# A change to a kernel

A Trainium2 kernel in raw Bass for eight cores. Each change is traced through the code before it is run; then its result is given, and at the end why.

## The reference

~~~python
import jax, jax.numpy as jnp
from jax import lax
import numpy as np
D_MODEL = 2048
BATCH = 8
SEQ = 2048
DEPTH = 4
CHUNK = 64
QBLK = 128
EPS = 1e-6
A_HEADS = 8
A_NOPE = 128
A_ROPE = 64
A_VDIM = 128
A_QLORA = 512
A_KVLORA = 256
ROPE_THETA = 10000.0
B_HEADS = 8
B_HDIM = 128
B_PREV = 8
B_BAND = (B_PREV + 1) * CHUNK
REL_CLIP = 128
SG_WIDTH = D_MODEL
SG_GROUPS = 8
SG_LEN = 128
A_WIDTH = A_HEADS * A_VDIM
B_WIDTH = B_HEADS * B_HDIM
AB_WIDTH = A_WIDTH + B_WIDTH
AB_IN = A_QLORA + A_KVLORA + A_ROPE + 3 * B_WIDTH + AB_WIDTH
N_EVEN = (DEPTH + 1) // 2
N_ODD = DEPTH // 2
kernel_name = "hybrid_mla_bandattn_gmlp_sandwich_adaln"
def rmsnorm(x, g):
    xf = x.astype(jnp.float32)
    y = xf * lax.rsqrt(jnp.mean(xf * xf, axis=-1, keepdims=True) + EPS)
    return y.astype(x.dtype) * g
def layernorm(x, g, b):
    xf = x.astype(jnp.float32)
    mu = jnp.mean(xf, axis=-1, keepdims=True)
    var = jnp.mean(jnp.square(xf - mu), axis=-1, keepdims=True)
    return ((xf - mu) * lax.rsqrt(var + EPS)).astype(x.dtype) * g + b
def rope(x, pos):
    half = x.shape[-1] // 2
    freqs = ROPE_THETA ** (-jnp.arange(half, dtype=jnp.float32) / half)
    ang = pos[:, None] * freqs[None, :]
    cos = jnp.cos(ang)[:, None, :].astype(x.dtype)
    sin = jnp.sin(ang)[:, None, :].astype(x.dtype)
    x1, x2 = x[..., :half], x[..., half:]
    return jnp.concatenate([x1 * cos - x2 * sin, x1 * sin + x2 * cos], axis=-1)
def chunk_causal_attention(q, k, v):
    bsz, s_len, h, dk = q.shape
    nb = s_len // QBLK
    scale = dk ** -0.5
    qb = q.reshape(bsz, nb, QBLK, h, dk).swapaxes(0, 1)
    kchunk = jnp.arange(s_len) // CHUNK
    def one(args):
        qi, i = args
        s = jnp.einsum('bqhd,bkhd->bhqk', qi, k, preferred_element_type=jnp.float32) * scale
        qchunk = (i * QBLK + jnp.arange(QBLK)) // CHUNK
        mask = kchunk[None, :] <= qchunk[:, None]
        p = jax.nn.softmax(jnp.where(mask, s, -jnp.inf), axis=-1)
        return jnp.einsum('bhqk,bkhd->bqhd', p.astype(v.dtype), v)
    o = lax.map(one, (qb, jnp.arange(nb)))
    return o.swapaxes(0, 1).reshape(bsz, s_len, h, v.shape[-1])
def chunk_band_attention(q, k, v, rel_table):
    bsz, s_len, h, d = q.shape
    nc = s_len // CHUNK
    scale = d ** -0.5
    pad = ((0, 0), (B_PREV * CHUNK, 0), (0, 0), (0, 0))
    kp = jnp.pad(k, pad)
    vp = jnp.pad(v, pad)
    rel = (B_PREV * CHUNK + jnp.arange(CHUNK))[:, None] - jnp.arange(B_BAND)[None, :]
    bias = rel_table[:, jnp.clip(rel, -REL_CLIP, REL_CLIP) + REL_CLIP].astype(jnp.float32)
    def one(i):
        qi = lax.dynamic_slice_in_dim(q, i * CHUNK, CHUNK, axis=1)
        kb = lax.dynamic_slice_in_dim(kp, i * CHUNK, B_BAND, axis=1)
        vb = lax.dynamic_slice_in_dim(vp, i * CHUNK, B_BAND, axis=1)
        s = jnp.einsum('bqhd,bkhd->bhqk', qi, kb, preferred_element_type=jnp.float32) * scale + bias[None]
        valid = (i - B_PREV) * CHUNK + jnp.arange(B_BAND) >= 0
        p = jax.nn.softmax(jnp.where(valid[None, None, None, :], s, -jnp.inf), axis=-1)
        return jnp.einsum('bhqk,bkhd->bqhd', p.astype(vb.dtype), vb)
    o = lax.map(one, jnp.arange(nc))
    return o.swapaxes(0, 1).reshape(bsz, s_len, h, d)
def mla_band_mixer(h, w_in, g_q, w_uq, g_kv, w_ukv, rel_table, w_out, pos):
    bsz, s_len, _ = h.shape
    z = h @ w_in
    o1 = A_QLORA
    o2 = o1 + A_KVLORA
    o3 = o2 + A_ROPE
    o4 = o3 + B_WIDTH
    o5 = o4 + B_WIDTH
    o6 = o5 + B_WIDTH
    cq, ckv, kr, bq, bk, bv, gate = jnp.split(z, [o1, o2, o3, o4, o5, o6], axis=-1)
    q = (rmsnorm(cq, g_q) @ w_uq).reshape(bsz, s_len, A_HEADS, A_NOPE + A_ROPE)
    q = jnp.concatenate([q[..., :A_NOPE], rope(q[..., A_NOPE:], pos)], axis=-1)
    kv = (rmsnorm(ckv, g_kv) @ w_ukv).reshape(bsz, s_len, A_HEADS, A_NOPE + A_VDIM)
    kr = rope(kr[:, :, None, :], pos)
    k = jnp.concatenate([kv[..., :A_NOPE], jnp.broadcast_to(kr, (bsz, s_len, A_HEADS, A_ROPE))], axis=-1)
    oa = chunk_causal_attention(q, k, kv[..., A_NOPE:]).reshape(bsz, s_len, A_WIDTH)
    shp = (bsz, s_len, B_HEADS, B_HDIM)
    ob = chunk_band_attention(bq.reshape(shp), bk.reshape(shp), bv.reshape(shp), rel_table)
    ob = ob.reshape(bsz, s_len, B_WIDTH)
    y = jnp.concatenate([oa, ob], axis=-1) * jax.nn.silu(gate)
    return y @ w_out
def spatial_gating_mixer(h, w_in, ln_g, ln_b, w_s, b_s, w_out):
    bsz, s_len, _ = h.shape
    u, v, gate = jnp.split(h @ w_in, 3, axis=-1)
    v = layernorm(v, ln_g, ln_b)
    n = s_len // SG_LEN
    dg = SG_WIDTH // SG_GROUPS
    v = v.reshape(bsz, n, SG_LEN, SG_GROUPS, dg)
    cpos = jnp.arange(SG_LEN) // CHUNK
    mask = cpos[None, :] <= cpos[:, None]
    ws = jnp.where(mask[None], w_s, jnp.zeros((), w_s.dtype))
    sv = jnp.einsum('gij,bnjgd->bnigd', ws, v) + b_s.T[:, :, None]
    y = u * sv.reshape(bsz, s_len, SG_WIDTH) * jax.nn.silu(gate)
    return y @ w_out
def setup_inputs(seed: int = 0) -> dict:
    key = jax.random.key(seed)
    ks = jax.random.split(key, 20)
    f32 = jnp.float32
    nrm = lambda k, shp, s: jax.random.normal(k, shp, f32) * s
    return {
        "x": nrm(ks[0], (BATCH, SEQ, D_MODEL), 1.0),
        "c": nrm(ks[1], (BATCH, D_MODEL), 1.0),
        "w_mod": nrm(ks[2], (DEPTH, D_MODEL, 3 * D_MODEL), 0.5 * D_MODEL ** -0.5),
        "b_mod": nrm(ks[3], (DEPTH, 3 * D_MODEL), 0.01),
        "g_pre": 1.0 + nrm(ks[4], (DEPTH, D_MODEL), 0.05),
        "g_post": 1.0 + nrm(ks[5], (DEPTH, D_MODEL), 0.05),
        "ab_w_in": nrm(ks[6], (N_EVEN, D_MODEL, AB_IN), D_MODEL ** -0.5),
        "a_g_q": 1.0 + nrm(ks[7], (N_EVEN, A_QLORA), 0.05),
        "a_w_uq": nrm(ks[8], (N_EVEN, A_QLORA, A_HEADS * (A_NOPE + A_ROPE)), A_QLORA ** -0.5),
        "a_g_kv": 1.0 + nrm(ks[9], (N_EVEN, A_KVLORA), 0.05),
        "a_w_ukv": nrm(ks[10], (N_EVEN, A_KVLORA, A_HEADS * (A_NOPE + A_VDIM)), A_KVLORA ** -0.5),
        "b_rel_bias": nrm(ks[11], (N_EVEN, B_HEADS, 2 * REL_CLIP + 1), 0.5),
        "ab_w_out": nrm(ks[12], (N_EVEN, AB_WIDTH, D_MODEL), AB_WIDTH ** -0.5),
        "sg_w_in": nrm(ks[13], (N_ODD, D_MODEL, 3 * SG_WIDTH), D_MODEL ** -0.5),
        "sg_ln_g": 1.0 + nrm(ks[14], (N_ODD, SG_WIDTH), 0.05),
        "sg_ln_b": nrm(ks[15], (N_ODD, SG_WIDTH), 0.01),
        "sg_w_s": nrm(ks[16], (N_ODD, SG_GROUPS, SG_LEN, SG_LEN), 0.5 * SG_LEN ** -0.5),
        "sg_b_s": 1.0 + nrm(ks[17], (N_ODD, SG_GROUPS, SG_LEN), 0.05),
        "sg_w_out": nrm(ks[18], (N_ODD, SG_WIDTH, D_MODEL), SG_WIDTH ** -0.5),
    }
def reference(x, c, w_mod, b_mod, g_pre, g_post, ab_w_in, a_g_q, a_w_uq, a_g_kv, a_w_ukv,
              b_rel_bias, ab_w_out, sg_w_in, sg_ln_g, sg_ln_b, sg_w_s, sg_b_s, sg_w_out):
    pos = jnp.arange(x.shape[1], dtype=jnp.float32)
    cs = jax.nn.silu(c)
    for l in range(DEPTH):
        mod = cs @ w_mod[l] + b_mod[l]
        shift, scale, gate = jnp.split(mod[:, None, :], 3, axis=-1)
        h = rmsnorm(x, g_pre[l]) * (1 + scale) + shift
        i = l // 2
        if l % 2 == 0:
            y = mla_band_mixer(h, ab_w_in[i], a_g_q[i], a_w_uq[i], a_g_kv[i], a_w_ukv[i],
                               b_rel_bias[i], ab_w_out[i], pos)
        else:
            y = spatial_gating_mixer(h, sg_w_in[i], sg_ln_g[i], sg_ln_b[i], sg_w_s[i],
                                     sg_b_s[i], sg_w_out[i])
        x = x + gate * rmsnorm(y, g_post[l])
    return x
~~~

## The kernel

This version passes the check below. Parts that the changes do not touch are left out, as marked.

~~~python
import numpy as np
from contextlib import ExitStack
import concourse.bass as bass
import concourse.mybir as mybir
from concourse.bass_utils import run_bass_kernel_spmd
F32 = mybir.dt.float32
BF16 = mybir.dt.bfloat16
AF = mybir.ActivationFunctionType
ALU = mybir.AluOpType
S = 2048
D = 2048
DEPTH = 4
# ... lines 13 to 34 left out
class Prog:
# ... lines 36 to 74 left out
    def op(self, eng, fn, r=(), w=(), wp=(), sig=True, dma=False):
# ... lines 76 to 81 left out
        if eng != "pe":
            xs = [t for t in (*r, *w, *wp) if t.psum]
# ... lines 84 to 96 left out
        else:
            xs = ()
# ... lines 99 to 162 left out
    def emit(self, eng, e):
        seen = {}
        for waits, fn, inc in self.stream[eng]:
            for k, v in waits.items():
                if seen.get(k, 0) >= v:
                    continue
# ... lines 169 to 174 left out
def build(depth=DEPTH):
    Tok.ALL = []
    nc = bass.Bass("TRN2", target_bir_lowering=False)
    def din(name, shape, dt=F32):
        return nc.dram_tensor(name, list(shape), dt, kind="ExternalInput").ap()
    def dscr(name, shape, dt):
        return nc.dram_tensor(name, list(shape), dt).ap()
    x_in = din("x", [S, D])
    ccol = din("ccol", [128, 16])
    w_mod = din("w_mod", [4, D, 6144])
    b_mod = din("b_mod", [4, 6144])
    g_pre = din("g_pre", [4, D])
    g_post = din("g_post", [4, D])
    ab_w_in = din("ab_w_in", [2, D, 5952])
# ... lines 189 to 204 left out
    XS = [dscr("XA", [S, D], F32), dscr("XB", [S, D], F32)]
    MODROW = dscr("MODROW", [4, 3, D], F32)
    VR = dscr("VR", [S, D], F32)
    es = ExitStack()
    with es:
        def sb(name, shape, dt):
            return es.enter_context(nc.sbuf_tensor(name, list(shape), dt))
        RG = [sb("RG0", [128, 32800], BF16), sb("RG1", [128, 32800], BF16)]
        G = [RG[r][:, 0:32768].rearrange("p (k t) -> p k t", t=2048) for r in range(2)]
        W = sb("W", [128, 16384], BF16)
        R = sb("R", [128, 11 * 2048 + 32], BF16)
        PS = es.enter_context(nc.psum_tensor("PS", [128, 4096], F32))
# ... lines 217 to 221 left out
        ccol_t = sb("ccol_t", [128, 16], F32)
        P = Prog(nc, es)
        GT = [[[Tok("G%d_%d_%d" % (r, k, t)) for t in range(16)] for k in range(16)] for r in range(2)]
# ... lines 225 to 228 left out
        PS_t = [Tok("PS%d" % i, psum=True) for i in range(8)]
        c_t = Tok("consts")
# ... lines 231 to 233 left out
        X_t = {id(XS[0]): [Tok("XA%d" % i) for i in range(16)], id(XS[1]): [Tok("XB%d" % i) for i in range(16)],
               id(out): [Tok("out%d" % i) for i in range(16)], id(x_in): [Tok("xin%d" % i) for i in range(16)]}
        MR_t = [[Tok("MR%d_%d" % (l, k)) for k in range(3)] for l in range(4)]
        VR_t = [Tok("VR%d" % i) for i in range(16)]
        def gt(r, ks, ts_):
            return [GT[r][k][t] for k in ks for t in ts_]
        T16 = range(16)
        def Rb(a, n):
            x = 32 if a >= 24 else 0
            assert a >= 24 or a + n <= 24
            return R[:, a * 512 + x:(a + n) * 512 + x]
        def Rf(a, n):
            return Rb(a, n).bitcast(F32)
        def RT(a, n):
            ks = []
            for k in range(a, a + n):
                if 16 <= k < 24:
                    ks += V_t[(k - 16) * 1024 // 1032:((k - 15) * 1024 - 1) // 1032 + 1]
                else:
                    ks.append(Rt[k])
            return list(dict.fromkeys(ks))
        def Wb(a, n):
            return W[:, a * 512:(a + n) * 512]
        def Wf(a, n):
            return Wb(a, n).bitcast(F32)
        def WT(a, n):
            return Wt[a:a + n]
        def bank(b):
            return PS[:, b * 512:(b + 1) * 512]
        def mm(o, lhsT, rhs, start, stop, r, w, sig, skip=False):
            if skip:
                P.op("pe", lambda e: e.matmul(o, lhsT, rhs, start=start, stop=stop, skip_group_check=True), r=r, w=w, sig=sig)
            else:
                P.op("pe", lambda e: e.matmul(o, lhsT, rhs, start=start, stop=stop), r=r, w=w, sig=sig)
        def act(o, i, func, r, w=(), wp=(), bias=None, scale=None, accum=None):
            kw = {}
            if bias is not None:
                kw["bias"] = bias
            if scale is not None:
                kw["scale"] = scale
            if accum is not None:
                kw["accum_out"] = accum
            P.op("act", lambda e: e.activation(out=o, in_=i, func=func, **kw), r=r, w=w, wp=wp)
        def ts(eng, o, i, s1, s2, op0, op1, r, w=(), wp=()):
# ... lines 278 to 281 left out
        def stt(eng, o, i0, sc, i1, op0, op1, r, w=(), wp=()):
            P.op(eng, lambda e: e.scalar_tensor_tensor(o, i0, sc, i1, op0, op1), r=r, w=w, wp=wp)
        def tt(eng, o, i0, i1, op, r, w=(), wp=()):
            P.op(eng, lambda e: e.tensor_tensor(o, i0, i1, op), r=r, w=w, wp=wp)
        def cp(eng, o, i, r, w=(), wp=()):
            P.op(eng, lambda e: e.tensor_copy(o, i), r=r, w=w, wp=wp)
        def recip(o, i, r, w=(), wp=()):
            P.op("dve", lambda e: e.reciprocal(o, i), r=r, w=w, wp=wp)
        def mset(eng, o, val, w=(), wp=()):
            P.op(eng, lambda e: e.memset(o, val), w=w, wp=wp)
        def dma(q, o, i, r=(), w=(), wp=()):
            P.op(q, lambda e: e.dma_start(out=o, in_=i), r=r, w=w, wp=wp, dma=True)
        def dmaT(o, i, r=(), w=(), wp=()):
            P.op("sp", lambda e: e.dma_start_transpose(out=o, in_=i), r=r, w=w, wp=wp, dma=True)
        rr = {"bank": 0, "st": 0}
        def nb():
            b = rr["bank"] % 8
            rr["bank"] += 1
            return b
# ... lines 301 to 304 left out
        def tile(t):
            return slice(t * 128, (t + 1) * 128)
        def rstd_of(c, s_, n, k=0):
            act(st[:, c + k + 1:c + k + 2], st[:, c + k:c + k + 1], AF.Sqrt, r=s_, w=s_, bias=EPS, scale=1.0 / n)
            recip(st[:, c + k + 2:c + k + 3], st[:, c + k + 1:c + k + 2], r=s_, w=s_)
            return st[:, c + k + 2:c + k + 3]
        def wload(view, src, toks):
            dma("pool", view, src.rearrange("(k p) c -> p k c", p=128), w=toks)
        def strip_rows(v):
            return v.rearrange("(j c) -> j c", c=512).unsqueeze(1).to_broadcast([4, 32, 512])
        def mod_load(l, k, s, buf, toks):
            wload(buf.rearrange("p (k c) -> p k c", c=2048), w_mod[l, s * 256:(s + 1) * 256, k * 2048:(k + 1) * 2048], toks)
        def mod_mm(l, k, s, buf, toks, b, gtile, gtoks):
            if gtile is None and s == 0:
                dma("sp", acc[:], strip_rows(b_mod[l, k * 2048:(k + 1) * 2048]), w=[acc_t])
            if gtile is not None and s == 3:
                dma("sp", gtile, strip_rows(b_mod[l, k * 2048:(k + 1) * 2048]), w=gtoks)
            bv = buf.rearrange("p (k c) -> p k c", c=2048)
            for q in range(2):
                kc = 2 * s + q
                for j in range(4):
                    mm(bank(b)[32 * j:32 * j + 32, :], csrep[:, kc * 32:kc * 32 + 32], bv[:, q, j * 512:(j + 1) * 512], q == 0, q == 1,
                       r=toks + [c_t], w=[PS_t[b]], sig=(q == 1))
            if gtile is not None and s == 0:
                cp("dve", acc[:], bank(b), r=[PS_t[b]], w=[acc_t])
            else:
                tt("dve", acc[:], acc[:], bank(b), ALU.add, r=[PS_t[b], acc_t], w=[acc_t])
            if gtile is not None and s == 5:
                tt("dve", acc[:], acc[:], gtile, ALU.add, r=[acc_t] + gtoks, w=[acc_t])
                if k:
                    dma("sp", gtile, strip_rows(g_pre[l] if k == 1 else g_post[l]), w=gtoks)
            if s == 7:
                res, rest = (acc[:], [acc_t]) if gtile is None else (gtile, gtoks)
                if k == 1:
                    stt("dve", gtile, acc[:], 1.0, gtile, ALU.add, ALU.mult, r=[acc_t] + gtoks, w=gtoks)
                elif k == 2:
                    tt("dve", gtile, acc[:], gtile, ALU.mult, r=[acc_t] + gtoks, w=gtoks)
                elif gtile is not None:
                    cp("dve", gtile, acc[:], r=[acc_t], w=gtoks)
                dma("sp", MODROW[l, k].rearrange("(j c) -> j c", c=512), res[0:128:32, :], r=rest, w=[MR_t[l][k]])
        def rep_row(v):
            return v.unsqueeze(0).to_broadcast([128, v.shape[0]])
        def consts():
            dma("sp", ccol_t[:], ccol[:, :], wp=[c_t])
            dma("sp", crep_t[:], crep[:, :], wp=[c_t])
            act(ccol_t[:], ccol_t[:], AF.Silu, r=[c_t], w=[c_t])
            cp("dve", csrep[:].rearrange("p (k c) -> p k c", c=32), ccol_t[:].unsqueeze(2).to_broadcast([128, 16, 32]), r=[c_t], w=[c_t])
        A_KB, B_KB = 8, 16
        HT_ = [("R", 40), ("W", 24)]
        def b3(v):
            return v.rearrange("p (a b) -> p a b", b=256)
        def xbuf(t, hx):
            k = (t + 2) % 3
            if k == 2:
                return b3(Wf(16, 8)), WT(16, 8)
            if hx is None:
                return b3(Rf(24 + 8 * k, 8)), RT(24 + 8 * k, 8)
            return G[hx][:, 8 * k:8 * k + 8, 1024:1536].bitcast(F32), gt(hx, range(8 * k, 8 * k + 8), range(8, 12))
        def htbuf(t):
            k, a = HT_[t % 2]
            return (Rb(a, 4), RT(a, 4)) if k == "R" else (Wb(a, 4), WT(a, 4))
        def load_ab(l):
            dma("sp", Rf(A_KB, 8), rep_row(MODROW[l, 1]), r=[MR_t[l][1]], w=RT(A_KB, 8))
            dma("sp", Rf(B_KB, 8), rep_row(MODROW[l, 0]), r=[MR_t[l][0]], w=RT(B_KB, 8))
        def h_scale(x, xt, ht, htt):
            c, s_ = newst()
# ... lines 371 to 378 stand in the diff
            def loadx(t):
                x, xt = xbuf(t, hx)
                dma("sp", x, b3(Xcur[tile(t), :]), r=[X_t[id(Xcur)][t]], w=xt)
            def chain_a(t):
                bs = 4 * (t % 2)
                ps = PS[:, bs * 512:(bs + 4) * 512]
                pt = PS_t[bs:bs + 4]
                x, xt = xbuf(t, hx)
                c, s_ = newst()
                act(G[yr][:, :, tile(t)], ps.rearrange("p (k c) -> p k c", c=128), AF.Square, r=pt, w=s_ + gt(yr, T16, [t]), accum=st[:, c:c + 1])
                rs = rstd_of(c, s_, D)
                stt("dve", ps, ps, rs, Rf(0, 8), ALU.mult, ALU.mult, r=s_ + RT(0, 8), w=pt)
                tt("dve", x, x, b3(ps), ALU.add, r=pt + xt, w=xt)
                dma("sp", b3(Xnext[tile(t), :]), x, r=xt, w=[X_t[id(Xnext)][t]])
            def chain_b(t):
                x, xt = xbuf(t, hx)
                ht, htt = htbuf(t)
                h_scale(x, xt, ht, htt)
                h_shift(x, xt, ht, htt, yr, t)
            loadx(0)
            dma("sp", Rf(0, 8), rep_row(MODROW[l, 2]), r=[MR_t[l][2]], w=RT(0, 8))
            loadx(1)
            loadx(2)
            if not last:
                load_ab(l + 1)
            for t in range(16):
                bs = 4 * (t % 2)
                for cg in corder:
                    for n in range(begun.get(cg, 0) if begun and t == 0 else 0, 16):
                        out_mm(yr, wout, t, cg, n, ym)
                chain_a(t)
                if last:
                    if t + 3 < 16:
                        loadx(t + 3)
                else:
                    if t >= 1:
                        chain_b(t - 1)
                        if t + 2 < 16:
                            loadx(t + 2)
            if not last:
                chain_b(15)
        def out_mm(yr, wout, t, cg, n, ym):
            b = 4 * (t % 2) + cg
            wv, wt = wout(cg, n)
            mm(bank(b), G[yr][:, ym[n], tile(t)], wv, n == 0, n == 15, r=[GT[yr][ym[n]][t]] + wt, w=[PS_t[b]], sig=(n == 15))
        YC = [0, 1, 2, 3, 4, 5, 6, 8, 9, 7, 10, 11, 12, 13, 14, 15]
        def load_lowrank_rows(i):
            dma("sp", Wf(28, 2), rep_row(a_g_q[i]), w=WT(28, 2))
            dma("sp", Wf(30, 1), rep_row(a_g_kv[i]), w=WT(30, 1))
        def load_lowrank_rest(i):
            wload(Wb(0, 10).rearrange("p (k c) -> p k c", c=320), ab_w_in[i, :, 512:832], WT(0, 10))
            for kc in range(4):
                dma("pool", Wb(12 + kc, 1).rearrange("p (h c) -> p h c", c=64),
                    a_w_uq[i, kc * 128:(kc + 1) * 128, :].rearrange("p (h c) -> p h c", c=192)[:, :, 128:192], w=WT(12 + kc, 1))
        def cq_tile(t, hr, yr, wcq, wcqt, late=None):
            b = nb()
            for kc in range(16):
                mm(bank(b), G[hr][:, kc, tile(t)], wcq[:, kc, :], kc == 0, kc == 15, r=[GT[hr][kc][t]] + wcqt(kc), w=[PS_t[b]], sig=(kc == 15))
            k = t % 6
            ch, q = 1 + k // 2, k % 2
            sg = G[yr][:, ch, q * 512:(q + 1) * 512]
            sgt = gt(yr, [ch], range(4 * q, 4 * q + 4))
# ... lines 441 to 443 left out
            stt("dve", sg, bank(b), rs, Wf(28, 2), ALU.mult, ALU.mult, r=[PS_t[b]] + s_ + WT(28, 2), w=sgt)
            def put():
                dmaT(G[yr][:, 12:16, tile(t)], sg, r=sgt, w=gt(yr, range(12, 16), [t]))
# ... lines 447 to 450 left out
        def ckv_pass(hr, yr):
            Y = G[yr]
            RC, RS = Rf(0, 4), Rf(4, 4)
            SG = (12, 14, 20, 22)
            def stage(t):
                a = SG[t % 4]
                return Rb(a, 2), RT(a, 2)
            for t in range(4):
                sv, svt = stage(t)
                mset("dve", sv[:, 832:960], 0.0, w=svt)
            def swap(v):
                return v[:, ::-1, :]
            def ckv(t):
                b = nb()
                for kc in range(16):
                    mm(bank(b)[:, 0:320], G[hr][:, kc, tile(t)], Wb(0, 10)[:, kc * 320:(kc + 1) * 320], kc == 0, kc == 15,
                       r=[GT[hr][kc][t]] + WT(0, 10), w=[PS_t[b]], sig=(kc == 15))
                sv, svt = stage(t)
                c, s_ = newst()
                tmp, tmt = Rf(36 + t % 2, 1), RT(36 + t % 2, 1)
# ... lines 471 to 474 left out
                tt("dve", tmp[:, 0:64], kr, RC[:, cs], ALU.mult, r=[PS_t[b]] + RT(0, 4), w=tmt)
                tt("dve", tmp[:, 64:128].rearrange("p (a c) -> p a c", c=32), swap(kr.rearrange("p (a c) -> p a c", c=32)),
                   RS[:, cs].rearrange("p (a c) -> p a c", c=32), ALU.mult, r=[PS_t[b]] + RT(4, 4), wp=tmt)
                stt("dve", sv[:, 512:768], bank(b)[:, 0:256], rs, Wf(30, 1), ALU.mult, ALU.mult, r=[PS_t[b]] + s_ + WT(30, 1), wp=svt)
                both = sv[:, 768:1024].rearrange("p (a c) -> p a c", c=64)[:, 0:4:3, :]
                tt("pool", both, tmp[:, 0:64].unsqueeze(1).to_broadcast([128, 2, 64]), tmp[:, 64:128].unsqueeze(1).to_broadcast([128, 2, 64]), ALU.add,
                   r=tmt, wp=svt)
            def qr(t):
                b = nb()
                for kc in range(4):
                    mm(bank(b), Y[:, 12 + kc, tile(t)], Wb(12 + kc, 1), kc == 0, kc == 3, r=[GT[yr][12 + kc][t]] + WT(12 + kc, 1), w=[PS_t[b]], sig=(kc == 3))
                sv, svt = stage(t)
                a1, a2 = 28 + 2 * (t % 2), 32 + 2 * (t % 2)
                m1, m1t, m2, m2t = Rf(a1, 2), RT(a1, 2), Rf(a2, 2), RT(a2, 2)
                cs = slice(t * 64, (t + 1) * 64)
                pv = bank(b).rearrange("p (h c) -> p h c", c=64)
                tt("dve", m1.rearrange("p (h c) -> p h c", c=64), pv, RC[:, cs].unsqueeze(1).to_broadcast([128, 8, 64]), ALU.mult,
                   r=[PS_t[b]] + RT(0, 4), w=m1t)
                pw = bank(b).rearrange("p (h a c) -> p h a c", a=2, c=32)[:, :, ::-1, :]
                tt("dve", m2.rearrange("p (h a c) -> p h a c", a=2, c=32), pw,
                   RS[:, cs].rearrange("p (a c) -> p a c", c=32).unsqueeze(1).to_broadcast([128, 8, 2, 32]), ALU.mult,
                   r=[PS_t[b]] + RT(4, 4), w=m2t)
                tt("pool", sv[:, 0:512], m1, m2, ALU.add, r=m1t + m2t, wp=svt)
                dmaT(Y[:, 4:12, tile(t)], sv, r=svt, w=gt(yr, range(4, 12), [t]))
# ... lines 499 to 501 left out
        def even_layer(i, l, hr, mods, lowrank, wout):
            yr = 1 - hr
            H, Y = G[hr], G[yr]
            w_in = ab_w_in[i]
            ROPE_C = [4, 5, 6, 7]
            yc = YC
            def ldg(n):
                a = 16 + 8 * (n % 2) if n < 8 else 16 + 4 * (n % 2)
                wload(Wb(a, 4).rearrange("p (k c) -> p k c", c=128), w_in[:, 3904 + n * 128:4032 + n * 128], WT(a, 4))
            def ldw(n):
                if n < 8:
                    a = 16 + 8 * (n % 2)
                    wload(Wb(a + 4, 1).rearrange("p (k c) -> p k c", c=128), a_w_uq[i, :, n * 192:n * 192 + 128], WT(a + 4, 1))
                    wload(Wb(a + 5, 1).rearrange("p (k c) -> p k c", c=256), a_w_ukv[i, :, n * 256:(n + 1) * 256], WT(a + 5, 1))
                else:
                    m, p = n - 8, n % 2
                    for a, c0 in ((4 * p, 832), (8 + 4 * p, 1856)):
                        wload(Wb(a, 4).rearrange("p (k c) -> p k c", c=128), w_in[:, c0 + m * 128:c0 + (m + 1) * 128], WT(a, 4))
            def ldv(p):
                wload(Wb(24, 8).rearrange("p (k c) -> p k c", c=256), w_in[:, 2880 + p * 256:2880 + (p + 1) * 256], WT(24, 8))
            def ldtb(m):
                a = 24 + 2 * (m % 2)
                v = Rf(a, 2)[:, 0:384]
                dma("sp", v, tb43[i, m], w=RT(a, 2))
                ts("dve", v, v, crep_t[:, i * 8 + m:i * 8 + m + 1], 128.0 ** 0.5, ALU.subtract, ALU.mult, r=RT(a, 2) + [c_t], w=RT(a, 2))
# ... lines 527 to 529 left out
            gate_done = set()
# ... lines 531 to 549 left out
            def evac(eng, o, b, cols, w):
                if eng == "act":
                    act(o, bank(b)[:, cols], AF.Copy, r=[PS_t[b]], w=w)
                else:
                    cp("dve", o, bank(b)[:, cols], r=[PS_t[b]], w=w)
# ... lines 555 to 570 left out
            def proj(nkc, wv, wt, rhs, tg, done):
                def one(kc):
                    def f(b, last):
                        rv, rt = rhs(kc, tg)
                        mm(bank(b), wv[:, kc, :], rv, kc == 0, last, r=wt + rt, w=[PS_t[b]], sig=last)
                    return f
                return group([(one(kc), 1.0) for kc in range(nkc)], done)
            def rhs_h(kc, tg):
                return H[:, kc, tg * 512:(tg + 1) * 512], gt(hr, [kc], range(4 * tg, 4 * tg + 4))
# ... lines 580 to 719 left out
            mq = list(mods)
# ... lines 721 to 724 left out
            def mbuf(k):
                if k < n_a:
                    a = 8 * (k % 2)
                    return Wb(a, 8), WT(a, 8)
                return RG[yr][:, 12 * 2048:14 * 2048], gt(yr, [12, 13], T16)
            def m_load():
                k = mstate["load"]
                mstate["load"] += 1
                buf, toks = mbuf(k)
                mod_load(*mq[k], buf, toks)
            def m_mm():
                k = mstate["mm"]
                mstate["mm"] += 1
                buf, toks = mbuf(k)
# ... lines 739 to 808 left out
            def pv_stage(x):
# ... lines 810 to 812 left out
                for j in range(c0 // 128, c1 // 128):
# ... lines 814 to 816 left out
                    mm(o, pt[:, j * 128:(j + 1) * 128], vv[:, kt, :], idx == 0 and j % 2 == 0, last, r=vt(kt) + ptt, w=[PS_t[b]],
                       sig=last or j == c1 // 128 - 1, skip=True)
# ... lines 819 to 841 left out
            def poll(n, hj):
# ... lines 843 to 849 left out
                elif len(mq) and 7 <= n <= 10:
                    third = n_head[n] // 3
# ... lines 852 to 916 left out
        def odd_layer(i, l, hr, mods, next_wcq):
# ... lines 918 to 924 left out
            wsT = Rb(40, 2).rearrange("p (g i) -> p g i", i=128)
            wst = RT(40, 2)
            raw = Rb(42, 2).rearrange("p (g j) -> p g j", j=128)
# ... lines 928 to 932 left out
            def tmpb():
                k = 2 * (tk["tmp"] % 3)
                tk["tmp"] += 1
                return Rf(k, 2), RT(k, 2)
            def setup(part):
                bsr, bsrt = Rf(8, 4), RT(8, 4)
                on, ont = Rb(24, 1)[:, 0:128], RT(24, 1)
                if part:
                    return setup2(bsr, bsrt, on, ont, part - 1)
                dma("sp", lng, lng_col[:, i * 16:(i + 1) * 16], w=lt)
                dma("sp", lnb, lnb_col[:, i * 16:(i + 1) * 16], wp=lt)
                dma("pool", raw, sg_w_s[i].rearrange("g i j -> i g j"), w=rawt)
                mset("dve", raw[0:64, :, 64:128], 0.0, wp=rawt)
                dmaT(wsT, Rb(42, 2), r=rawt, w=wst)
                dma("sp", bsr, rep_row(sg_b_s[i]), w=bsrt)
                mset("dve", on, 1.0, w=ont)
            def setup2(bsr, bsrt, on, ont, half):
                if True:
                    b = nb()
                    mm(bank(b), on, Rb(40, 2)[:, half * 512:(half + 1) * 512], True, True, r=ont + wst, w=[PS_t[b]], sig=True)
                    for j in range(8):
                        fc = half * 8 + j
                        g = fc // 2
                        stt("dve", E[:, fc, :], bank(b)[:, (g % 4) * 128:(g % 4 + 1) * 128], lnb[:, fc:fc + 1], bsr[:, g * 128:(g + 1) * 128],
                            ALU.mult, ALU.add, r=[PS_t[b]] + lt + bsrt, wp=Et)
            bank_st = [Tok("bst%d" % t) for t in range(16)]
            def v_tile(cg, t):
                b = nb()
                a = 16 * (cg % 2)
                wv = Wb(a, 16).rearrange("p (k c) -> p k c", c=512)
                for kc in range(16):
                    mm(bank(b), H[:, kc, tile(t)], wv[:, kc, :], kc == 0, kc == 15, r=gt(hr, [kc], [t]) + WT(a, 16), w=[PS_t[b]], sig=(kc == 15))
                s_, stt_ = tmpb()
                act(s_, bank(b), AF.Copy, r=[PS_t[b]], w=stt_)
                dma("sp", VR[tile(t), cg * 512:(cg + 1) * 512], s_, r=stt_, wp=[VR_t[t]])
                o = BST[:, t * 24 + cg * 6:t * 24 + cg * 6 + 6]
                P.op("dve", lambda e: e.bn_stats(o, bank(b)), r=[PS_t[b]], wp=[bank_st[t]])
                if cg == 3:
# ... lines 971 to 974 left out
                    act(st[:, c + 2:c + 3], st[:, c + 1:c + 2], AF.Sqrt, r=q_, w=q_, bias=EPS, scale=1.0)
                    recip(st2[:, 2 * t:2 * t + 1], st[:, c + 2:c + 3], r=q_, w=[st2_t[t]])
                    stt("dve", st2[:, 2 * t + 1:2 * t + 2], st[:, c:c + 1], -1.0, st2[:, 2 * t:2 * t + 1], ALU.mult, ALU.mult,
                        r=q_ + [st2_t[t]], w=[st2_t[t]])
            def v_load(t):
                a = 8 + 8 * (t % 2)
                dma("sp", Rf(a, 8), VR[tile(t), :], r=[VR_t[t]], w=RT(a, 8))
            def v_norm(t):
                a = 8 + 8 * (t % 2)
                va = 24 + 4 * (t % 2)
                act(Rb(va, 4), Rf(a, 8), AF.Identity, r=RT(a, 8) + [st2_t[t]], w=RT(va, 4), bias=st2[:, 2 * t + 1:2 * t + 2], scale=st2[:, 2 * t:2 * t + 1])
            ug_done = set()
            sv_done = set()
            def mix(t):
                va = 24 + 4 * (t % 2)
                for q in range(4):
                    b = nb()
                    for j in range(4):
                        fc = 4 * q + j
                        mm(bank(b)[:, j * 128:(j + 1) * 128], Rb(va, 4)[:, fc * 128:(fc + 1) * 128], wsT[:, fc // 2, :], True, True,
                           r=RT(va, 4) + wst, w=[PS_t[b]], sig=(j == 3))
# ... lines 996 to 998 left out
                    for fc in fcs:
                        j = fc - 4 * q
                        src = bank(b)[:, j * 128:(j + 1) * 128]
                        if fc in late:
                            if tmp is None:
                                tmp, tmt = tmpb()
                            stt("dve", tmp[:, j * 128:(j + 1) * 128], src, lng[:, fc:fc + 1], E[:, fc, :], ALU.mult, ALU.add,
                                r=[PS_t[b]] + lt + Et, wp=tmt)
                        else:
                            stt("dve", Y[:, fc, tile(t)], src, lng[:, fc:fc + 1], E[:, fc, :], ALU.mult, ALU.add,
                                r=[PS_t[b]] + lt + Et, w=gt(yr, [fc], [t]))
                    if late:
                        j0, j1 = late[0] - 4 * q, late[-1] - 4 * q + 1
                        yv = Y[:, 4 * q + j0:4 * q + j1, tile(t)]
                        yt = gt(yr, late, [t])
                        tt("pool", yv, tmp[:, j0 * 128:j1 * 128].rearrange("p (c t) -> p c t", t=128), yv, ALU.mult, r=tmt + yt, w=yt)
                sv_done.add(t)
            def pair_views(pr):
                a = 16 * (pr % 2)
                return (Wb(a, 8).rearrange("p (k c) -> p k c", c=256), WT(a, 8), Wb(a + 8, 8).rearrange("p (k c) -> p k c", c=256), WT(a + 8, 8))
            def pair_load(pr):
                u, ut, g, gtt = pair_views(pr)
                wload(u, w_in[:, pr * 256:(pr + 1) * 256], ut)
                wload(g, w_in[:, 4096 + pr * 256:4096 + (pr + 1) * 256], gtt)
            def unit(fc, tg):
# ... lines 1024 to 1026 left out
                bg = nb()
                bu = nb()
                for b, wv, wt in ((bg, g, gtt), (bu, u, ut)):
                    for kc in range(16):
                        mm(bank(b), wv[:, kc, cs], H[:, kc, rs], kc == 0, kc == 15, r=gt(hr, [kc], range(4 * tg, 4 * tg + 4)) + wt, w=[PS_t[b]], sig=(kc == 15))
# ... lines 1032 to 1035 left out
                if nd:
                    yv = Y[:, fc, tg * 512:tg * 512 + nd * 128]
                    yt = gt(yr, [fc], range(4 * tg, 4 * tg + nd))
                    tt("pool", sg[:, 0:nd * 128], sg[:, 0:nd * 128], yv, ALU.mult, r=sgt + yt, w=sgt)
                tt("dve", Y[:, fc, rs], bank(bu), sg, ALU.mult, r=[PS_t[bu]] + sgt, w=gt(yr, [fc], ts_))
                ug_done.add((fc, tg))
            mq = list(mods)
            state = {"load": 0, "mm": 0, "mix": 0, "vl": 0, "vn": 0}
            per = [2, 2, 2, 2, 2, 2, 2, 2, 3, 3, 2, 0]
            def next_weights(p):
                if p + 1 < 4:
                    wv_load(i, p + 1)
                elif p + 1 < 12:
# ... lines 1049 to 1051 left out
            def m_load(p):
# ... lines 1053 to 1056 left out
                state.setdefault("buf", []).append(a)
                mod_load(*mq[k], Wb(a, 8), WT(a, 8))
            def m_mm():
                k = state["mm"]
                state["mm"] += 1
                a = state["buf"].pop(0)
                mod_mm(*mq[k], Wb(a, 8), WT(a, 8), nb(), Rf(42, 2), RT(42, 2))
            SETUP = [(0, 6), (1, 2), (1, 5)]
            for p in range(12):
                nm = per[p] if mq else 0
# ... lines 1067 to 1073 left out
                for s in range(steps):
# ... lines 1075 to 1085 left out
                            setup(SETUP.index((p, s)))
                        if p == 3:
                            if s == 2:
                                v_load(0)
                                v_load(1)
                            if s >= 7 and s % 2 == 1:
                                v_norm((s - 7) // 2)
                                v_load((s - 7) // 2 + 2)
                                if s >= 9:
                                    mix((s - 9) // 2)
                                    state["mix"] += 1
                    else:
                        pr = p - 4
                        if p == 9 and s == 7:
                            wload(Rb(24, 16).rearrange("p (k c) -> p k c", c=512), sg_w_out[i, :, 1024:1536], RT(24, 16))
                        if pr < 7:
                            unit(2 * pr + s // 4, s % 4)
                        else:
                            unit(2 * pr + s % 2, s // 2)
                            if s == 0:
                                wload(Wb(0, 16).rearrange("p (k c) -> p k c", c=512), sg_w_out[i, :, 1536:2048], WT(0, 16))
                            if s % 2 == 1:
                                tg = s // 2
                                if tg < 2:
                                    wload(H[:, :, tg * 512:(tg + 1) * 512], sg_w_out[i, :, tg * 512:(tg + 1) * 512], gt(hr, T16, range(4 * tg, 4 * tg + 4)))
                                elif tg == 3 and next_wcq is not None:
                                    next_wcq(hr)
                        if state["mix"] < 16:
                            t = state["mix"]
                            if t + 1 < 16:
                                v_norm(t + 1)
                                if t + 3 < 16:
                                    v_load(t + 3)
                            mix(t)
                            state["mix"] += 1
                while todo:
                    m_mm()
                    todo -= 1
                    if todo == 0 and p < 11:
                        next_weights(p)
# ... lines 1126 to 1176 stand in the diff
            dma("sp", Rf(4, 4), ropes[:, :], w=RT(4, 4))
        def whole():
            startup()
            Xcur = x_in
            hr = 0
            for l in range(depth):
                yr = 1 - hr
                i = l // 2
                last = l + 1 == depth
                Xnext = out if last else XS[(l + 1) % 2]
                if l % 2 == 0:
                    mods = []
                    if l == 0:
                        mods += [(0, 2, s) for s in range(8)]
                    if not last:
                        mods += [(l + 1, k, s) for k in (1, 2, 0) for s in range(8)]
                    elif mods:
                        mods += [(0, 0, s) for s in range(8)]
                    if l:
                        late = []
                        for t in range(16):
                            cq_tile(t, hr, yr, G[yr][:, :, 1536:2048], lambda kc: gt(yr, [kc], range(12, 16)), late)
                        for f in late:
                            f()
                        dma("sp", Rf(0, 4), ropec[:, :], w=RT(0, 4))
                        dma("sp", Rf(4, 4), ropes[:, :], w=RT(4, 4))
                    def wo(cg, n):
                        return G[hr][:, n, cg * 512:(cg + 1) * 512], gt(hr, [n], range(4 * cg, 4 * cg + 4))
                    begun = even_layer(i, l, hr, mods, lambda: ckv_pass(hr, yr), wo)
                    if not last:
                        wv_load(i, 0)
                    boundary(l, yr, YC, wo, (0, 1, 2, 3), Xcur, Xnext, last, begun)
                else:
                    mods = [] if last else [(l + 1, k, s) for k in (1, 0, 2) for s in range(8)]
                    nw = None
                    if not last:
                        def nw(r):
                            wload(G[r][:, :, 1536:2048], ab_w_in[i + 1, :, 0:512], gt(r, T16, range(12, 16)))
                    odd_layer(i, l, hr, mods, nw)
                    if not last:
                        load_lowrank_rows(i + 1)
                    def wo(cg, n):
                        if cg < 2:
                            return G[hr][:, n, cg * 512:(cg + 1) * 512], gt(hr, [n], range(4 * cg, 4 * cg + 4))
                        if cg == 2:
                            return Rb(24 + n, 1), RT(24 + n, 1)
                        return Wb(n, 1), WT(n, 1)
                    boundary(l, yr, range(16), wo, (3, 2, 0, 1), Xcur, Xnext, last, odd=True)
                    if not last:
                        load_lowrank_rest(i + 1)
                hr = yr
# ... lines 1228 to 1230 left out
        for t in X_t[id(out)]:
            _merge(fin_, t.w)
        P.stream["sp"].append((fin_, None, None))
        with nc.Block() as block:
            @block.tensor
            def _(e):
                P.emit("pe", e)
            @block.scalar
            def _(e):
                P.emit("act", e)
            @block.vector
            def _(e):
                P.emit("dve", e)
            @block.gpsimd
            def _(e):
                P.emit("pool", e)
            @block.sync
            def _(e):
                P.emit("sp", e)
        build.stats = {e: len(s) for e, s in P.stream.items()}
    return nc
def _host_inputs(inputs, b):
# ... lines 1253 to 1276 left out
    d = {
        "x": x, "ccol": col(c),
        "w_mod": inputs["w_mod"], "b_mod": inputs["b_mod"],
        "g_pre": inputs["g_pre"], "g_post": inputs["g_post"],
        "ab_w_in": inputs["ab_w_in"], "a_g_q": inputs["a_g_q"], "a_w_uq": inputs["a_w_uq"],
# ... lines 1282 to 1289 left out
def kernel(**inputs):
# ... lines 1291 to 1304 left out
    res = run_bass_kernel_spmd(nc, in_maps, core_ids=list(range(8)))
    return np.stack([np.asarray(r["out"]) for r in res.results], axis=0).astype(np.float32)
~~~

## The check

Each version is built for the chip and then run in the instruction-level simulator with its race detector on. The run must end, and the outputs must be finite and agree with the reference within bounds. A version can fail by a data race, a semaphore race, a deadlock, NaN or inf, wrong values, a read of memory that it has not written, or a refusal by the build. The simulator fills memory that was never written with NaN and refuses most reads of bytes that still belong to an earlier tile.

## Change 1, to the kernel above

~~~diff
--- before.py
+++ after.py
@@ -371,8 +371,8 @@
             act(b3(ht), x, AF.Square, r=xt, w=s_ + htt, accum=st[:, c:c + 1])
             rs = rstd_of(c, s_, D)
             stt("dve", x, x, rs, b3(Rf(A_KB, 8)), ALU.mult, ALU.mult, r=xt + s_ + RT(A_KB, 8), w=xt)
-        def h_shift(x, xt, ht, htt, hr, t):
-            tt("dve", b3(ht), x, b3(Rf(B_KB, 8)), ALU.add, r=xt + RT(B_KB, 8), w=htt)
+        def h_shift(x, xt, ht, htt, hr, t, eng="dve"):
+            tt(eng, b3(ht), x, b3(Rf(B_KB, 8)), ALU.add, r=xt + RT(B_KB, 8), w=htt)
             dmaT(G[hr][:, :, tile(t)], ht, r=htt, w=gt(hr, T16, [t]))
         def boundary(l, yr, ym, wout, corder, Xcur, Xnext, last, begun=None, odd=False):
             hx = 1 - yr if odd else None
@@ -1126,51 +1126,83 @@
         def startup():
             hr, yr = 0, 1
             consts()
+            csb = Wb(24, 4).rearrange("p (k c) -> p k c", c=128)
+            cp("dve", csb, ccol_t[:].unsqueeze(2).to_broadcast([128, 16, 128]), r=[c_t], w=WT(24, 4))
+            one = Rf(0, 1)[0:1, 0:128]
+            mset("dve", one, 1.0, w=RT(0, 1))
+            bias = Wf(0, 16)[0:1, :]
+            dma("sp", bias, b_mod[0:1, 0:4096], w=WT(0, 16))
+            A, B = Rf(A_KB, 8), Rf(B_KB, 8)
+            dma("sp", B, rep_row(g_pre[0]), w=RT(B_KB, 8))
             xs = {}
             for t in range(16):
-                k = (6, 7, 0, 1)[t] if t < 4 else 2 + t % 4
+                if t in (8, 9):
+                    ks = range(8 * (t - 8), 8 * (t - 7))
+                    xs[t] = (G[hr][:, 8 * (t - 8):8 * (t - 7), 1536:2048].bitcast(F32), gt(hr, ks, range(12, 16)))
+                    continue
+                k = (6, 7, 0, 1, 2, 3, 4, 5, 0, 0, 2, 3, 4, 5, 2, 3)[t]
                 xs[t] = (b3(RG[yr][:, k * 4096:(k + 1) * 4096].bitcast(F32)), gt(yr, [2 * k, 2 * k + 1], T16))
             mq = [(0, k, s) for k in (1, 0) for s in range(8)]
             def mbuf(k):
                 j = k % 8
                 return RG[hr][:, j * 4096:(j + 1) * 4096], gt(hr, [2 * j, 2 * j + 1], T16)
-            def loadx(t):
+            def loadx(t, after=()):
                 x, xt = xs[t]
-                dma("sp", x, b3(x_in[tile(t), :]), r=[X_t[id(x_in)][t]], w=xt)
+                dma("sp", x, b3(x_in[tile(t), :]), r=[X_t[id(x_in)][t]] + list(after), w=xt)
+            def rows(k):
+                _, third, s = mq[k]
+                buf, toks = mbuf(k)
+                bs = 0 if third else 4
+                bv = buf.rearrange("p (k c) -> p k c", c=2048)
+                if s == 0:
+                    for j in range(4):
+                        mm(bank(bs + j), one, bias[:, third * 2048 + j * 512:third * 2048 + (j + 1) * 512], True, False,
+                           r=RT(0, 1) + WT(0, 16), w=[PS_t[bs + j]], sig=(j == 3))
+                for q in range(2):
+                    for j in range(4):
+                        mm(bank(bs + j), csb[:, 2 * s + q, :], bv[:, q, j * 512:(j + 1) * 512], False, s == 7 and q == 1,
+                           r=toks + WT(24, 4), w=[PS_t[bs + j]], sig=(q == 1 and j == 3))
             for k in range(8):
                 mod_load(*mq[k], *mbuf(k))
-            for t in range(8):
+            NP = 6
+            for t in range(NP):
                 loadx(t)
             load_lowrank_rows(0)
+            WCQ = Rb(28, 16).rearrange("p (k c) -> p k c", c=512)
+            junk, jt = Rb(4, 4), RT(4, 4)
+            def scale(t):
+                x, xt = xs[t]
+                h_scale(x, xt, junk, jt)
             for k in range(16):
-                mod_mm(*mq[k], *mbuf(k), nb(), Wf(24, 2), WT(24, 2))
+                rows(k)
                 if k == 7:
-                    dma("sp", Rf(A_KB, 8), rep_row(MODROW[0, 1]), r=[MR_t[0][1]], w=RT(A_KB, 8))
+                    stt("dve", A, PS[:, 0:2048], 1.0, B, ALU.add, ALU.mult, r=PS_t[0:4] + RT(B_KB, 8), w=RT(A_KB, 8))
                 if k + 8 < 16:
                     mod_load(*mq[k + 8], *mbuf(k + 8))
-            WCQ = Rb(28, 16).rearrange("p (k c) -> p k c", c=512)
-            wload(WCQ, ab_w_in[0, :, 0:512], RT(28, 16))
-            dma("sp", Rf(B_KB, 8), rep_row(MODROW[0, 0]), r=[MR_t[0][0]], w=RT(B_KB, 8))
-            load_lowrank_rest(0)
+                if k == 3:
+                    wload(WCQ, ab_w_in[0, :, 0:512], RT(28, 16))
+            for t in range(NP):
+                scale(t)
             HTS = [(Rb(24, 4), RT(24, 4)), (Wb(16, 4), WT(16, 4)), (Wb(20, 4), WT(20, 4))]
-            sc = set()
-            def scale(t):
-                if t in sc:
-                    return
-                sc.add(t)
-                x, xt = xs[t]
-                ht, htt = HTS[t % 3]
-                h_scale(x, xt, ht, htt)
-            for t in range(8):
-                scale(t)
+            after = mbuf(14)[1][:1]
+            for t in range(NP, 10):
+                loadx(t, after)
             for t in range(19):
                 if t < 16:
                     x, xt = xs[t]
                     ht, htt = HTS[t % 3]
-                    scale(t)
-                    h_shift(x, xt, ht, htt, hr, t)
-                    if 4 <= t < 12:
-                        loadx(t + 4)
+                    if t == 0:
+                        tt("dve", b3(ht), x, b3(PS[:, 2048:4096]), ALU.add, r=xt + PS_t[4:8], w=htt)
+                        dmaT(G[hr][:, :, tile(t)], ht, r=htt, w=gt(hr, T16, [t]))
+                        act(B, PS[:, 2048:4096], AF.Copy, r=PS_t[4:8], w=RT(B_KB, 8))
+                    else:
+                        h_shift(x, xt, ht, htt, hr, t, "pool" if t % 3 else "dve")
+                    if t + 4 >= NP and t + 4 < 16:
+                        scale(t + 4)
+                    if 4 <= t < 10:
+                        loadx(t + 6)
+                    if t == 5:
+                        load_lowrank_rest(0)
                 if t >= 3:
                     cq_tile(t - 3, hr, yr, WCQ, lambda kc: RT(28 + kc, 1))
             dma("sp", Rf(0, 4), ropec[:, :], w=RT(0, 4))
~~~

### Trace

1. The diff, hunk by hunk.
   - `h_shift` gains `eng="dve"`; with "pool" the SBUF add of `x` and `Rf(B_KB, 8)` runs on GpSimd.
   - `startup` adds `csb` in Wb(24,4), `one` in Rf(0,1), `bias` in Wf(0,16) on one partition, and loads g_pre[0] into `B` = Rf(16,8).
   - The `xs` map changes: t = 8, 9 go to G[0] chunks 0..7 and 8..15, columns 1536:2048; the others go to RG[1] slots.
   - `rows(k)` replaces `mod_mm`: PSUM banks 0..3 for third 1→`third`=1, banks 4..7 for third 0.
   - `A` comes from PS[:, 0:2048]; six tiles are preloaded; WCQ loads at k == 3; `junk` is Rb(4,4).
   - The main loop adds from PSUM at t == 0, copies to `B` with ACT, and prefetches with `loadx(t + 6)` and `scale(t + 4)`.

2. Banks in `rows`. mq is (0,1,s) then (0,0,s). `bs = 0 if third else 4`: scale uses banks 0..3, shift banks 4..7. Bias offset is `third * 2048 + j * 512`: b_mod columns 2048:4096 for scale, 0:2048 for shift, matching shift, scale, gate order. Each bank has one group: bias matmul start=True, then 16 matmuls with start=False, stop on s == 7, q == 1. One matmul writes 128 partitions by 512 fp32, one bank. No other group enters these banks until `cq_tile`.

3. Is the bias matmul legal? `one` is fp32 [1,128], `bias` slice fp32 [1,512], contraction 1, both on partition 0. The following matmuls are bf16 in the same accumulation group; PSUM accumulates in fp32 in either case. Nothing printed forbids fp32 operands, and each matmul has matching operand dtypes. Wf(0,16) has 16*512 bf16 = 4096 fp32, which exactly holds b_mod[0:1, 0:4096]. Both operands have writers: the memset on RT(0,1), the DMA on WT(0,16). Closed.

4. csb: Wb(24,4) has 2048 bf16 = 16 × 128; written from `ccol_t` after Silu through c_t. Is it overwritten before its last read? `load_lowrank_rows(0)` writes Wf(28,2) and Wf(30,1), tokens 28..30; csb holds 24..27. HTS uses W 16..23. Main-loop `load_lowrank_rest(0)` writes W 0..9 and 12..15 at t == 5, after the matmuls; the tokens order it against the bias reads. Closed.

5. The x buffers. Slots of 4096 bf16 in RG[1]: k=0..7, slot k = chunks 2k,2k+1. t=0..7 take 6,7,0,1,2,3,4,5; t=10..15 take 2,3,4,5,2,3. `cq_tile` staging uses chunks 1..3 (slots 0, 1) and transposes into chunks 12..15 (slots 6, 7).
   - `cq_tile(0)` is issued at iteration 3. It stages in chunk 1, slot 0 = tile 2, whose shift was issued at t=2. `cq_tile(2)` (t=5) stages chunk 2, slot 1 = tile 3, shifted at t=3.
   - Its transposes hit chunks 12..15, tiles 0 and 1, shifted at t = 0, 1.
   - Tiles 4..7 occupy chunks 4..11, outside staging. Tile 10 (slot 2) loads at t=4 after h_shift(4); tile 11 at t=5; 12 at 6; 13 at 7; 14 (slot 2) at t=8 via `loadx(14)`, while tile 10 is still needed until t=10.

6. Follow that collision. `loadx(t + 6)` for 4 ≤ t < 10 loads t=10..15. k for t is the list `(6,7,0,1,2,3,4,5,0,0,2,3,4,5,2,3)`: index 10→2, 11→3, 12→4, 13→5, 14→2, 15→3. Tile 14 is loaded into slot 2 at iteration 8, and 15 into slot 3 at iteration 9. Tile 10 is loaded at iteration 4, scaled at iteration 6 by `scale(t + 4)`, and shifted at iteration 10. At iteration 8 the DMA overwrites scaled tile 10 in program order, with the tokens ordering it properly after the scale. `scale(14)` is called at iteration 10, after h_shift(10) in that same iteration. So h_shift(10) reads tile 14's raw x, then writes it as H for tile 10. Likewise h_shift(11) reads raw tile 15. Is a token check able to object? The tracker orders a legitimate write before a read; it cannot know the intent. Both buffers hold written data, so no NaN.

7. Recheck of the slots for that finding. Slots 2..5 are first freed by tiles 4..7 at iterations 4..7: loads 10, 11, 12, 13. Iteration 8 frees tile 8's own buffer in G[0], not slot 2. The line `if 4 <= t < 10: loadx(t + 6)` has no guard for 14 and 15, and `xs[14]` is the same slice as `xs[10]` since k = 2 for both. The lead is 6 while the reuse distance is 4. The overwrite precedes the read on every schedule, by the order in which the ops are recorded: loadx(14) is recorded at t=8, h_shift(10) at t=10. The deduction rests on `P.op` honouring record order, as its tokens are designed to.

8. Tiles 8 and 9 in G[0] columns 1536:2048, token columns 12..15. The mod buffers mbuf also live in RG[0]; chunks 0..15. `loadx(6..9, after)` is issued after all `rows`; tokens order it after matmul reads. H for tiles 12..15 is written at iterations 12..15, after tiles 8, 9 are shifted. The view [128, 8, 512] bf16 bitcasts to [128, 8, 256] fp32, matching b3. H tiles 0..11 sit in columns 0:1536, apart from these. Closed.

9. Remaining places. `junk` Rb(4,4) is 4..7, apart from `one` at 0 and A at 8..15; B at 16..23 is 4096 bf16 columns. WCQ 28..43 and HTS Rb(24,4) do not meet. Pool add touches only SBUF, `ht` and `x` and B, so GpSimd's lack of PSUM access is respected. The ACT copy into `B` at t=0 follows the `A` read of g_pre by tokens; the bank tokens order `cq_tile` banks after it. With t == 0, `tt` has one PSUM input; the `A` stt too.

10. Weighing. Steps 6 and 7 give an ordered, finite overwrite: H rows of tiles 10 and 11 in layer 0 would come from unscaled tokens of tiles 14 and 15. This then feeds q, k, v and the output; 256 of 2048 rows are wrong in the first mixer and later rows attend to them. Nothing before it looks like a race, hang or refusal. The forecast is finite, wrong values, well beyond rounding.

Verdict before the run: it gives wrong values (chance of passing: 5 in 100).

### Result

The version gave wrong values.

~~~text
output 0 (8, 2048, 2048): relative error 1.413e-01 (under 2e-2 is asked for); farthest at (7, 1326, 303): 5.432054042816162 for -0.12912462651729584
~~~

## Trying a fix

Step 6 found this fault: sequence row 1326 in the message lies in tile 10 (rows 1280 to 1407), which `loadx(14)` overwrites. A repair must issue `loadx(14)` and `loadx(15)` after `h_shift` of tiles 10 and 11, yet before `scale(14)` and `scale(15)`.

~~~diff
--- before.py
+++ after.py
@@ -1198,7 +1198,9 @@
                     else:
                         h_shift(x, xt, ht, htt, hr, t, "pool" if t % 3 else "dve")
+                    if t in (10, 11):
+                        loadx(t + 4)
                     if t + 4 >= NP and t + 4 < 16:
                         scale(t + 4)
-                    if 4 <= t < 10:
+                    if 4 <= t < 8:
                         loadx(t + 6)
                     if t == 5:
~~~

Each of slots 2 and 3 is now refilled only after the shift of its second tile is recorded, and the x tokens hold the DMA behind that GpSimd or VectorE read. `scale(14)` and `scale(15)` wait for their loads; those loads depend only on earlier work, so no cycle forms. Every tile is still loaded once and no space is added. The remaining risk is a smaller value error hidden under the first. Chance of passing: 88 in 100.

The patched version passed the check.

The pass confirms the cause in the simulator; the patched version was not run on a chip. The patch cures the fault. It gives up the six-tile lead for tiles 14 and 15: each is now loaded in the iteration that scales it. The "must" above is too strict: a repair could also give tiles 14 and 15 buffers that hold no tile still to be read. By `"pool" if t % 3 else "dve"` the shifts of tiles 10 and 11 are both on GpSimd.

## Why change 1 failed

A slot's next load must be recorded after the last read of the tile it holds; the rule comes from the code. Before the change, `2 + t % 4` reused a slot every four tiles, and `loadx(t + 4)` followed `h_shift` of tile t, so lead and reuse distance agreed. A chip would give wrong values too, since the recorded order itself is wrong.

The trace in hindsight. The forecast was right, and by the real cause. Step 6 decided it, by setting the load lead of 6 against the slot list; step 7 confirmed it from the guard.

One statement in step 8 is too wide. "tokens order it after matmul reads" holds for tiles 8 and 9, whose buffers lie in the mod buffers. Tiles 6 and 7 lie in RG[1]; their `after` token is passed as a read, which calls for the load that wrote it and not for the matmuls that read it. No harm follows, because those matmuls read other bytes.

The result and the pass of the patched version bear out the record order of step 7. Steps 4 and 6 to 9, and the forecast for the patch, rest on the dependency tracker in `op`, most of whose body is left out. Step 3 quotes no rule for the fp32 bias matmul; the patched version keeps that matmul and passes.

To carry over. When a prefetch distance or a hand-written slot map is changed, check for each pair of tiles sharing a slot that the later tile's load is recorded after the earlier tile's last read; dependency tokens order the overwrite but do not prevent it.
